# Layer 0 gate tail into the layer 1 pool mixer: early scale for the first token tile through a GpSimd power, with the gate matmuls, weight pieces and band matmuls rescheduled

A Trainium2 kernel in raw Bass, reviewed for correctness before it was run.

## The reference

~~~python
import jax, jax.numpy as jnp
from jax import lax
import numpy as np
D_MODEL = 1024
BATCH = 1
SEQ = 256
DEPTH = 2
GRID_W = 64
N_HEADS = 8
KV_HEADS = 2
HEAD_DIM = 64
Q_PER_KV = N_HEADS // KV_HEADS
AXIS_DIM = HEAD_DIM // 2
ROPE_THETA = 10000.0
Q_BLOCK = 128
Q_DIM = N_HEADS * HEAD_DIM
KV_DIM = KV_HEADS * HEAD_DIM
CONV_CH = D_MODEL // 2
CONV_WIDTH = 31
IN_PROJ_DIM = Q_DIM + 2 * KV_DIM + 2 * CONV_CH
MIX_DIM = Q_DIM + CONV_CH
POOL_WINDOWS = (2, 4, 8, 16)
POOL_GROUPS = len(POOL_WINDOWS)
POOL_GC = D_MODEL // POOL_GROUPS
FFN_DIM = 2816
N_EXPERTS = 8
TOP_K = 2
EXPERT_DIM = 3584
PLE_DIM = 256
EPS = 1e-6
kernel_name = "hybrid_attn_conv_pool_moe_encoder"
def rms_norm(x, g):
    xf = x.astype(jnp.float32)
    y = xf * lax.rsqrt(jnp.mean(xf * xf, axis=-1, keepdims=True) + EPS)
    return (y * g.astype(jnp.float32)).astype(x.dtype)
def layer_norm(x, g, b):
    xf = x.astype(jnp.float32)
    mu = jnp.mean(xf, axis=-1, keepdims=True)
    var = jnp.mean(jnp.square(xf - mu), axis=-1, keepdims=True)
    y = (xf - mu) * lax.rsqrt(var + EPS)
    return (y * g.astype(jnp.float32) + b.astype(jnp.float32)).astype(x.dtype)
def axial_rope_tables(seq):
    rows = seq // GRID_W
    r = jnp.broadcast_to(jnp.arange(rows, dtype=jnp.float32)[:, None], (rows, GRID_W)).reshape(seq)
    c = jnp.broadcast_to(jnp.arange(GRID_W, dtype=jnp.float32)[None, :], (rows, GRID_W)).reshape(seq)
    inv = ROPE_THETA ** (-jnp.arange(0, AXIS_DIM, 2, dtype=jnp.float32) / AXIS_DIM)
    ang = jnp.concatenate([r[:, None] * inv, c[:, None] * inv], axis=-1)
    return jnp.cos(ang)[None, :, None, :], jnp.sin(ang)[None, :, None, :]
def apply_rope(x, cos, sin):
    xf = x.astype(jnp.float32)
    half = HEAD_DIM // 2
    x1, x2 = xf[..., :half], xf[..., half:]
    return jnp.concatenate([x1 * cos - x2 * sin, x2 * cos + x1 * sin], axis=-1).astype(x.dtype)
def block_attention(q, k, v):
    b, s = q.shape[0], q.shape[1]
    nb = s // Q_BLOCK
    qb = q.reshape(b, nb, Q_BLOCK, KV_HEADS, Q_PER_KV, HEAD_DIM).transpose(1, 0, 2, 3, 4, 5)
    scale = HEAD_DIM ** -0.5
    def one_block(q_blk):
        sc = jnp.einsum('bqhgd,bkhd->bhgqk', q_blk, k).astype(jnp.float32) * scale
        pr = jax.nn.softmax(sc, axis=-1).astype(v.dtype)
        return jnp.einsum('bhgqk,bkhd->bqhgd', pr, v)
    out = lax.map(one_block, qb)
    return out.transpose(1, 0, 2, 3, 4, 5).reshape(b, s, Q_DIM)
def attn_conv_mixer(hn, w_in, q_g, k_g, conv_w, conv_b, cln_g, cln_b, w_out, cos, sin):
    b, s, _ = hn.shape
    proj = jnp.einsum('bsd,de->bse', hn, w_in)
    q = proj[..., :Q_DIM].reshape(b, s, N_HEADS, HEAD_DIM)
    k = proj[..., Q_DIM:Q_DIM + KV_DIM].reshape(b, s, KV_HEADS, HEAD_DIM)
    v = proj[..., Q_DIM + KV_DIM:Q_DIM + 2 * KV_DIM].reshape(b, s, KV_HEADS, HEAD_DIM)
    u = proj[..., Q_DIM + 2 * KV_DIM:]
    q = apply_rope(rms_norm(q, q_g), cos, sin)
    k = apply_rope(rms_norm(k, k_g), cos, sin)
    a_out = block_attention(q, k, v)
    u = u[..., :CONV_CH] * jax.nn.sigmoid(u[..., CONV_CH:])
    u = lax.conv_general_dilated(
        u, conv_w[:, None, :], window_strides=(1,),
        padding=[(CONV_WIDTH // 2, CONV_WIDTH // 2)],
        dimension_numbers=('NWC', 'WIO', 'NWC'),
        feature_group_count=CONV_CH) + conv_b
    c_out = jax.nn.silu(layer_norm(u, cln_g, cln_b))
    mix = jnp.concatenate([a_out, c_out], axis=-1)
    return jnp.einsum('bse,ed->bsd', mix, w_out)
def multiscale_pool_mixer(hn, pool_w, pool_scale):
    b, s, d = hn.shape
    hf = hn.astype(jnp.float32)
    cs = jnp.concatenate([jnp.zeros((b, 1, d), jnp.float32), jnp.cumsum(hf, axis=1)], axis=1)
    t = jnp.arange(s)
    outs = []
    for g, w in enumerate(POOL_WINDOWS):
        left = w // 2
        right = w - 1 - left
        lo = jnp.clip(t - left, 0, s - 1)
        hi = jnp.clip(t + right, 0, s - 1)
        seg = cs[..., g * POOL_GC:(g + 1) * POOL_GC]
        win_sum = seg[:, hi + 1] - seg[:, lo]
        cnt = (hi - lo + 1).astype(jnp.float32)[None, :, None]
        outs.append(win_sum / cnt - hf[..., g * POOL_GC:(g + 1) * POOL_GC])
    y = jnp.stack(outs, axis=2).astype(hn.dtype)
    y = jnp.einsum('bsgc,gcd->bsgd', y, pool_w).reshape(b, s, d)
    return y * pool_scale
def swiglu(h, wg, wu, wd):
    return jnp.einsum('bsf,fd->bsd', jax.nn.silu(jnp.einsum('bsd,df->bsf', h, wg)) * jnp.einsum('bsd,df->bsf', h, wu), wd)
def moe_swiglu(h, router_w, wg, wu, wd):
    logits = jnp.einsum('bsd,de->bse', h, router_w).astype(jnp.float32)
    top_v, top_i = lax.top_k(logits, TOP_K)
    top_p = jax.nn.softmax(top_v, axis=-1)
    gates = jnp.einsum('bske,bsk->bse', jax.nn.one_hot(top_i, N_EXPERTS, dtype=jnp.float32), top_p).astype(h.dtype)
    out = jnp.zeros_like(h)
    for e in range(N_EXPERTS):
        out = out + gates[..., e:e + 1] * swiglu(h, wg[e], wu[e], wd[e])
    return out
def setup_inputs(seed: int = 0) -> dict:
    key = jax.random.key(seed)
    ks = iter(jax.random.split(key, 40))
    n_even = (DEPTH + 1) // 2
    n_odd = DEPTH // 2
    f32 = jnp.float32
    def nrm(shape, scale):
        return jax.random.normal(next(ks), shape, f32) * scale
    def gain(shape):
        return 1.0 + 0.05 * jax.random.normal(next(ks), shape, f32)
    return {
        "x": nrm((BATCH, SEQ, D_MODEL), 1.0),
        "p": nrm((DEPTH, BATCH, SEQ, PLE_DIM), 1.0),
        "norm_mix": gain((DEPTH, D_MODEL)),
        "norm_ffn": gain((DEPTH, D_MODEL)),
        "w_in": nrm((n_even, D_MODEL, IN_PROJ_DIM), D_MODEL ** -0.5),
        "q_norm": gain((n_even, HEAD_DIM)),
        "k_norm": gain((n_even, HEAD_DIM)),
        "conv_w": nrm((n_even, CONV_WIDTH, CONV_CH), CONV_WIDTH ** -0.5),
        "conv_b": nrm((n_even, CONV_CH), 0.02),
        "conv_ln_g": gain((n_even, CONV_CH)),
        "conv_ln_b": nrm((n_even, CONV_CH), 0.02),
        "w_out": nrm((n_even, MIX_DIM, D_MODEL), MIX_DIM ** -0.5),
        "ffn_wg": nrm((n_even, D_MODEL, FFN_DIM), D_MODEL ** -0.5),
        "ffn_wu": nrm((n_even, D_MODEL, FFN_DIM), D_MODEL ** -0.5),
        "ffn_wd": nrm((n_even, FFN_DIM, D_MODEL), FFN_DIM ** -0.5),
        "pool_w": nrm((n_odd, POOL_GROUPS, POOL_GC, POOL_GC), POOL_GC ** -0.5),
        "pool_scale": gain((n_odd, D_MODEL)),
        "router_w": nrm((n_odd, D_MODEL, N_EXPERTS), D_MODEL ** -0.5),
        "moe_wg": nrm((n_odd, N_EXPERTS, D_MODEL, EXPERT_DIM), D_MODEL ** -0.5),
        "moe_wu": nrm((n_odd, N_EXPERTS, D_MODEL, EXPERT_DIM), D_MODEL ** -0.5),
        "moe_wd": nrm((n_odd, N_EXPERTS, EXPERT_DIM, D_MODEL), EXPERT_DIM ** -0.5),
        "ple_norm": gain((DEPTH, D_MODEL)),
        "ple_gate_w": nrm((DEPTH, D_MODEL, D_MODEL), D_MODEL ** -0.5),
        "ple_proj": nrm((DEPTH, PLE_DIM, D_MODEL), PLE_DIM ** -0.5),
    }
def reference(x, p, norm_mix, norm_ffn, w_in, q_norm, k_norm, conv_w, conv_b,
              conv_ln_g, conv_ln_b, w_out, ffn_wg, ffn_wu, ffn_wd, pool_w,
              pool_scale, router_w, moe_wg, moe_wu, moe_wd, ple_norm,
              ple_gate_w, ple_proj):
    cos, sin = axial_rope_tables(x.shape[1])
    h = x
    for i in range(DEPTH):
        j = i // 2
        hn = rms_norm(h, norm_mix[i])
        if i % 2 == 0:
            h = h + attn_conv_mixer(hn, w_in[j], q_norm[j], k_norm[j], conv_w[j], conv_b[j],
                                    conv_ln_g[j], conv_ln_b[j], w_out[j], cos, sin)
            h = h + swiglu(rms_norm(h, norm_ffn[i]), ffn_wg[j], ffn_wu[j], ffn_wd[j])
        else:
            h = h + multiscale_pool_mixer(hn, pool_w[j], pool_scale[j])
            h = h + moe_swiglu(rms_norm(h, norm_ffn[i]), router_w[j], moe_wg[j], moe_wu[j], moe_wd[j])
        gate = jax.nn.sigmoid(jnp.einsum('bsd,de->bse', rms_norm(h, ple_norm[i]), ple_gate_w[i]))
        h = h + gate * jnp.einsum('bsk,kd->bsd', p[i], ple_proj[i])
    return h
_drawn_inputs = setup_inputs
def setup_inputs(seed=0):
    import zlib
    import numpy as np
    out = dict(_drawn_inputs(seed))
    spreads = {}
    factors = {'q_norm': 5.538, 'k_norm': 8.0, 'conv_b': 2.82, 'conv_ln_b': 3.522, 'ple_norm': 2.721}
    for name, (base, spread) in spreads.items():
        noise = np.random.default_rng([zlib.crc32(name.encode()), seed]).standard_normal(out[name].shape)
        drawn = base * np.exp(spread * noise) if base else spread * noise
        out[name] = __import__('jax').numpy.asarray(drawn.astype(out[name].dtype))
    for name, factor in factors.items():
        out[name] = (out[name] * factor).astype(out[name].dtype)
    return out
~~~

## The kernel before

This version passed the check below.

Parts that the change does not touch are left out, as marked.

~~~python
import concourse.bass as bass
import numpy as np
from concourse import mybir
F32 = mybir.dt.float32
F32R = mybir.dt.float32r
I32 = mybir.dt.int32
U32 = mybir.dt.uint32
ALU = mybir.AluOpType
ACT = mybir.ActivationFunctionType
AX = mybir.AxisListType
P = 128
D = 1024
SEQ = 256
T = SEQ // P
KT = D // P
GRID_W = 64
HEADS, KV_HEADS, HEAD_DIM = 8, 2, 64
HALF = HEAD_DIM // 2
QK = (HEADS + KV_HEADS) * HEAD_DIM
CONV_CH, CONV_W = 512, 31
CT = CONV_CH // P
PAD = CONV_W // 2
POOL_WINDOWS = (2, 4, 8, 16)
FFN = 2816
NE, EF = 8, 3584
PLE = 256
EPS = 1e-6
COLS = 512
ROWS = 4
PIECE = 1024
CHUNK = 4 * PIECE
RING = 7
AHEAD = 4
FREE_AFTER = 4
NOWHERE = -1000.0
REACH = max(POOL_WINDOWS) // 2
BAND = P + REACH
C_IDENT, C_IOTA, C_MEAN, C_ONES, C_BEFORE, C_COS, C_SIN, C_TOKEN, C_ROW, C_END = 0, 128, 256, 384, 512, 640, 704, 768, 770, 778
V_GAINS, V_CONV_W = 0, 6 * KT
V_CONV_B = V_CONV_W + CT * CONV_W
V_LN_G, V_LN_B, V_ROUTER = V_CONV_B + CT, V_CONV_B + 2 * CT, V_CONV_B + 3 * CT
V_END = V_ROUTER + KT * NE
# ... lines 43 to 64 left out
DENSE = dense_chunks()
EXPERT = expert_chunks()
RAW = (1, 2, 4, 5)
SCALED = (0, 3)
SHARED = 13
PE_TAPS = tuple((3, k) for k in range(CONV_W)) + tuple((2, k) for k in range(SHARED, CONV_W))
EARLY_TAPS = tuple((c, k) for k in range(13) for c in range(2))
LATE_TAPS = tuple((c, k) for k in range(13, CONV_W) for c in range(2))
LATE_TAPS = tuple(x for n, t in enumerate(LATE_TAPS) for x in ((t,) if n % 2 or n // 2 >= SHARED else (t, (2, n // 2))))
EARLY_DIAGS = 9
ND, NX = len(DENSE), len(EXPERT)
GROUPS = EF // COLS
XP = 4 * NX
MAIN = NE - 1
ITERS = MAIN + NE
COLUMNS = 2 * NE + 1
BLOCKS = ITERS + 1
FIRST = [sum(c[3] for c in DENSE[:n]) for n in range(ND + 1)]
PB = FIRST[ND]
# ... lines 84 to 93 left out
XSLOT = [slot_of(ND + i) for i in range(NX)]
XFILL = [sum(dmas_of(m) for m in range(1, ND) if slot_of(m) == XSLOT[i]) + 1 + sum(XSLOT[q] == XSLOT[i] for q in range(i))
         for i in range(NX)]
PER = NX // RING
LAST = [(name, j, 4) for name, j in EXPERT] + [("proj1", 0, 2), ("gate1", 0, 4), ("gate1", 1, 4)]
NL = len(LAST)
LPIECE = [sum(c[2] for c in LAST[:i]) for i in range(NL + 1)]
LSLOT = [XSLOT[i % NX] for i in range(NL)]
LFILL = [sum(LSLOT[q] == LSLOT[i] for q in range(1, i + 1)) for i in range(NL)]
def last_chunk(q):
    return max(i for i in range(NL) if LPIECE[i] <= q)
def kernel_program(nc, a, out):
    def sb(name, shape, dt=F32):
        return nc.alloc_sbuf_tensor(name, shape, dt)
    def sem(name):
        return nc.alloc_semaphore(name)
# ... lines 110 to 118 left out
    misc = sb("misc", [P, 2048])
    spread = sb("spread", [P, SEQ], F32R)
    tok_of = sb("tok_of", [P, 1], U32)
    row_of = sb("row_of", [P, T, 2], U32)
    cst = sb("cst", [P, C_END])
    vec = sb("vec", [P, V_END])
    gains = vec[:, V_GAINS:V_CONV_W].rearrange("p (i k) -> p i k", k=KT)
    conv_w = vec[:, V_CONV_W:V_CONV_B].rearrange("p (c w) -> p c w", c=CT)
    conv_b, ln_g, ln_b = vec[:, V_CONV_B:V_LN_G], vec[:, V_LN_G:V_LN_B], vec[:, V_LN_B:V_ROUTER]
    rw = vec[:, V_ROUTER:V_END].rearrange("p (k e) -> p k e", k=KT)
    ss = sb("ss", [P, 6, T])
    std = sb("std", [P, 6, T])
    rstd = sb("rstd", [P, 6, T])
    ss_half = sb("ss_half", [P, T, 2])
    half_bias = sb("half_bias", [P, T])
    eps = sb("eps", [P, 1])
    unused = sb("unused", [P, 2])
    s_small = sb("s_small", [P, 64])
    qk_scale = sb("qk_scale", [P, 2 * 20])
    rw_hi = sb("rw_hi", [P, KT, NE], F32R)
    rw_lo = sb("rw_lo", [P, KT, NE], F32R)
    rt = sb("rt", [P, 160])
    idx8 = sb("idx8", [P, T, 8], U32)
    slot_tab = sb("slot_tab", [P, T, COLUMNS])
    most = sb("most", [P, 1], I32)
    slot_tab_late = sb("slot_tab_late", [P, T * NE])
    ident = cst[:, C_IDENT:C_IOTA]
    iota = cst[:, C_IOTA:C_MEAN]
    mean_mat = cst[:, C_MEAN:C_ONES]
    ones_mat = cst[:, C_ONES:C_BEFORE]
    before_mat = cst[:, C_BEFORE:C_COS]
# ... lines 150 to 202 left out
    x_rows = nc.dram_tensor("x_rows", (SEQ, D), F32, kind="Internal").ap()
    y_rows = nc.dram_tensor("y_rows", (BLOCKS * P, D), F32, kind="Internal").ap()
    Y = nc.alloc_psum_tensor("Y", [P, 4, 512], F32)
    G = nc.alloc_psum_tensor("G", [P, 4, 512], F32)
# ... lines 207 to 223 left out
    tr_done, nhi_done, nlo_done = sem("tr_done"), sem("nhi_done"), sem("nlo_done")
    qkv_copied, qk_ss, qk_std, qk_rot = sem("qkv_copied"), sem("qk_ss"), sem("qk_std"), sem("qk_rot")
    qk_tr, qk_tr_copied = sem("qk_tr"), sem("qk_tr_copied")
    sig_done, glu_done, pads_set = sem("sig_done"), sem("glu_done"), sem("pads_set")
    conv_v = [sem(f"conv_v{c}") for c in range(3)]
    diag_a, conv_mm, conv_out = sem("diag_a"), sem("conv_mm"), sem("conv_out")
    table_set, q_sq, k_sq, k_zero = sem("table_set"), sem("q_sq"), sem("k_sq"), sem("k_zero")
    sc_done, neg_done, exp_done, nrm_done = sem("sc_done"), sem("neg_done"), sem("exp_done"), sem("nrm_done")
    pt_done, pt_copied, o_done, o_hi, o_lo = sem("pt_done"), sem("pt_copied"), sem("o_done"), sem("o_hi"), sem("o_lo")
    mean_mm, cent_done, sq_done, var_mm = sem("mean_mm"), sem("cent_done"), sem("sq_done"), sem("var_mm")
    lnstd_done, lnn_done, silu_c, c_hi, c_lo = sem("lnstd_done"), sem("lnn_done"), sem("silu_c"), sem("c_hi"), sem("c_lo")
    factor_d, factor_mm, factor_out, fscaled = sem("factor_d"), sem("factor_mm"), sem("factor_out"), sem("fscaled")
    fsilu, fmul, fhi, flo = sem("fsilu"), sem("fmul"), sem("fhi"), sem("flo")
    ptok_tr, p_hi, p_lo, sig_gate, gated = sem("ptok_tr"), sem("p_hi"), sem("p_lo"), sem("sig_gate"), sem("gated")
    gate_add, half_sq, bias_set, band_scaled = sem("gate_add"), sem("half_sq"), sem("bias_set"), sem("band_scaled")
    pool_scaled, pooled = sem("pool_scaled"), sem("pooled")
    bank_done = sem("bank_done")
    rw_hi_done, rw_lo_done, logit_mm, route_v, gap_exp = sem("rw_hi_done"), sem("rw_lo_done"), sem("logit_mm"), sem("route_v"), sem("gap_exp")
    logit_out, logit_tr = sem("logit_out"), sem("logit_tr")
    mask_done, rank_mm, tabs_done = sem("mask_done"), sem("rank_mm"), sem("tabs_done")
    pick_done = sem("pick_done")
    row_step = sem("row_step")
    gath_mm, xhi_done, xlo_done = sem("gath_mm"), sem("xhi_done"), sem("xlo_done")
    xsilu, xmul = sem("xsilu"), sem("xmul")
    at_mm, at_hi, at_lo = sem("at_mm"), sem("at_hi"), sem("at_lo")
    gain_in, x_rows_in, y_rows_in = sem("gain_in"), sem("x_rows_in"), sem("y_rows_in")
    row_scaled, x_scaled = sem("row_scaled"), sem("x_scaled")
    tok_mm, tok_out, x_row_in = sem("tok_mm"), sem("tok_out"), sem("x_row_in")
    y_out, rows_made, pair_add = sem("y_out"), sem("rows_made"), sem("pair_add")
    y_zero = sem("y_zero")
    pair_in = [sem(f"pair_in{t}") for t in range(T)]
# ... lines 255 to 286 left out
    def _(sp):
# ... lines 288 to 290 left out
        for t in range(T):
            sp.dma_start(h[:, t, :], a["x"][0, t * P:(t + 1) * P, :]).then_inc(x_in[t], 16)
        def load_ab(n, first, last, done):
            dst = ring[:, slot_of(n), :].rearrange("p (k h n) -> p k h n", k=KT, h=2)
            for half in range(2):
                at = 768 + half * CONV_CH + DENSE[n][2] * 256
                sp.dma_start(dst[:, first:last, half, :], w_in[:, first:last, at:at + 256]).then_inc(done, 16)
        for s in range(4):
            load_ab(0, 2 * s, 2 * s + 2, first_in[s])
        for n, chunk in enumerate(DENSE):
# ... lines 301 to 310 left out
            load(slot_of(n), *dense_source(*chunk))
        def expert_loads(first, last, base):
            with sp.Fori(first, last) as it:
                for i, (name, j) in enumerate(EXPERT):
# ... lines 315 to 327 left out
        def last_load(i):
            src, rows, width = last_source(i)
            dst = ring[:, LSLOT[i], 0:rows * width].rearrange("p (r n) -> p r n", r=rows)
            sp.dma_start(dst, src).then_inc(last_in[LSLOT[i]] if i else slot_in[LSLOT[i]], 16)
        def last_head(done):
            for i in range(RING + 1):
                sp.wait_ge(lo_done, PB + done * XP + 4 * (i - RING + 1))
                last_load(i)
        expert_loads(0, MAIN, 0)
# ... lines 337 to 352 left out
    def _(act):
# ... lines 354 to 359 left out
        did = [0]
        def hi_upto(last):
            while did[0] <= min(last, PB - 1):
                n = did[0]
# ... lines 364 to 367 left out
                if n >= PB - 2:
                    act.wait_ge(pool_scaled, 2 + 3 * (n - PB + 2))
                off = (n - FIRST[c]) * PIECE
                filled, value = (slot_in[s], 16 * fills_of(c)) if c else (first_in[n], 32)
                hi(n, filled, value, ring[:, s, off:off + PIECE])
                did[0] += 1
            for q in range(max(did[0] - PB, 0), last - PB + 1):
                act.wait_ge(pe_piece, PB + q - AHEAD + 1)
                hi(PB + q, slot_in[XSLOT[0]], 16 * XFILL[0], ring[:, XSLOT[0], q * PIECE:(q + 1) * PIECE])
                did[0] += 1
        def norm(i):
            act.activation(std[:, i, 0:1], eps[:, 0:1], ACT.Sqrt).then_inc(warm, 1)
            act.wait_ge(warm, i + 1)
            for t in range(T):
                act.wait_ge(h_ready, T * i + t + 1) if i else act.wait_ge(x_in[t], 16)
                act.activation(tok[:, t, :], h[:, t, :], ACT.Square, accum_out=ss[:, i, t:t + 1]).then_inc(ss_done, 1)
                act.wait_ge(ss_done, T * i + t + 1)
                act.activation(std[:, i, t:t + 1], ss[:, i, t:t + 1], ACT.Sqrt, bias=eps[:, 0:1], scale=1.0 / D).then_inc(std_done, 1)
        def norm_hi(i, bank=G8):
            for k in range(KT):
                act.wait_ge(tr_done, KT * i + (k | 1) + 1)
                act.activation(xT_hi[:, k, :], bank[:, k, :], ACT.Copy, scale=gains[:, i, k:k + 1]).then_inc(nhi_done, 1)
        act.wait_ge(eps_set, 1)
        norm(0)
# ... lines 392 to 396 left out
        def diagonals(last):
            while made[0] < min(last, len(PE_TAPS)):
                c, k = PE_TAPS[made[0]]
                act.activation(diag_of(made[0]), ident, ACT.Copy, scale=conv_w[:, c, k:k + 1]).then_inc(diag_a, 1)
                made[0] += 1
        hi_upto(2 + AHEAD)
# ... lines 403 to 416 left out
        act.wait_ge(qk_ss, 1)
        act.activation(s_small[:, 20:40], s_small[:, 0:20], ACT.Sqrt, bias=eps[:, 0:1], scale=1.0 / HEAD_DIM).then_inc(qk_std, 1)
        act.activation(unused[:, 1:2], eps[:, 0:1], ACT.Sigmoid)
        hi_upto(11 + AHEAD)
# ... lines 421 to 450 left out
        act.wait_ge(conv_mm, 1)
        act.activation(conv[:, 3, :], G[:, 3, 0:SEQ], ACT.Identity, bias=conv_b[:, 3:4]).then_inc(conv_out, 1)
        act.wait_ge(cent_done, 1)
        act.activation(ln_sq, conv, ACT.Square).then_inc(sq_done, 1)
        hi_upto(14 + AHEAD)
        act.wait_ge(var_mm, 1)
        act.activation(ln_std, G[:, 1, 0:SEQ], ACT.Sqrt, bias=eps[:, 0:1]).then_inc(lnstd_done, 1)
        act.wait_ge(lnn_done, 1)
        for c in range(CT + 1):
            if c < CT:
                act.activation(ln_out[:, c, :], conv[:, c, :], ACT.Silu, bias=ln_b[:, c:c + 1], scale=ln_g[:, c:c + 1]).then_inc(silu_c, 1)
            if c:
                act.wait_ge(silu_c, c)
# ... lines 464 to 474 left out
        last_group = max(c[2] for c in DENSE if c[0] == "ffn_wg")
        act.wait_ge(std_done, T * 2)
        for i in range(2):
            for t in range(T):
# ... lines 479 to 495 left out
        def gate(gate_end):
            act.activation(unused[:, 0:1], eps[:, 0:1], ACT.Sigmoid)
            act.wait_ge(rstd_done, T * 3)
            def sigmoid(b):
                if b < 2 * T - 1:
                    act.wait_ge(bank_done, 3 * 2 + b + 1)
                else:
                    act.wait_ge(pe_piece, gate_end)
                act.activation(tok[:, b // 2, (b % 2) * 512:(b % 2 + 1) * 512], Y[:, b, :], ACT.Sigmoid,
                               scale=rstd[:, 2, b // 2:b // 2 + 1]).then_inc(sig_gate, 1)
            def square(b):
                t, c = b // 2, slice((b % 2) * 512, (b % 2 + 1) * 512)
                act.wait_ge(gate_add, b + 1)
                act.activation(tok[:, t, c], h[:, t, c], ACT.Square, accum_out=ss_half[:, t, b % 2:b % 2 + 1]).then_inc(half_sq, 1)
            sigmoid(0)
            sigmoid(1)
            square(0)
            sigmoid(2)
            sigmoid(3)
            act.activation(std[:, 3, 0:1], eps[:, 0:1], ACT.Sqrt).then_inc(warm, 1)
            act.wait_ge(warm, 4)
            square(1)
            act.wait_ge(half_sq, 2)
            act.wait_ge(bias_set, 1)
            act.activation(std[:, 3, 0:1], ss_half[:, 0, 1:2], ACT.Sqrt, bias=half_bias[:, 0:1], scale=1.0 / D).then_inc(std_done, 1)
            square(2)
            square(3)
            act.wait_ge(half_sq, 2 * T)
            act.wait_ge(bias_set, 2)
            act.activation(std[:, 3, 1:2], ss_half[:, 1, 1:2], ACT.Sqrt, bias=half_bias[:, 1:2], scale=1.0 / D).then_inc(std_done, 1)
            act.sem_inc(ss_done, T)
        g0 = [n for n in range(ND) if DENSE[n][0] == "proj0"][0]
        norm_hi(2, Y8)
        for g, c0, c1, at in pool_scale:
            act.dma_start(at, a["pool_scale"][0:1, g * 256 + c0:g * 256 + c1].broadcast_to([P, c1 - c0])).then_inc(scale_in, 16)
        act.dma_start(bands, a["bands"].rearrange("p (t g n) -> p t g n", t=T, g=4)).then_inc(band_in, 16)
        hi_upto(FIRST[g0 + 1] - 1 + AHEAD)
        norm(2)
        hi_upto(PB - 1)
        gate(FIRST[g0 + 3])
        hi_upto(PB + 1)
        norm_hi(3)
        act.activation(rw_hi[:, :, :], rw, ACT.Copy).then_inc(rw_hi_done, 1)
        hi_upto(PB - 2 + AHEAD)
        norm_hi(4)
        norm(4)
        hi_upto(PB - 1 + AHEAD)
        act.wait_ge(route_v, 1)
        act.activation(rt[:, 48:50], rt[:, 46:48], ACT.Exp).then_inc(gap_exp, 1)
        for c in range(2):
            act.activation(Y[:, c, :], cst[:, 0:512], ACT.Copy, scale=0.0)
        act.activation(unused[:, 0:1], eps[:, 0:1], ACT.Silu)
        act.dma_start(gain_row, a["ffn_gain"][0:1, :].broadcast_to([P, D])).then_inc(gain_in, 16)
        for k in range(KT):
            act.wait_ge(gath_mm, 1 + k // 4)
            ins = act.activation(xg_hi[:, k, :], xg_bank[k // 4][:, (k % 4) * P:(k % 4 + 1) * P], ACT.Copy, scale=gains[:, 4, k:k + 1])
            if k % 4 == 3:
                ins.then_inc(xhi_done, 1)
        def gathered_hi(half, value):
            act.wait_ge(gath_mm, value)
            act.activation(xg_hi[:, 4 * half:4 * half + 4, :], xg_bank[half].rearrange("p (k n) -> p k n", k=4),
                           ACT.Copy).then_inc(xhi_done, 1)
        def experts(first, last, extra):
            with act.Fori(first, last) as it:
                for q in range(XP):
                    n = q + AHEAD
                    c, nxt = (n // 4) % NX, n // XP
                    act.wait_ge(pe_piece, it * XP + (PB + q + 1))
                    if n % 4 == 0:
                        act.wait_ge(slot_in[XSLOT[c]], it * (16 * PER) + 16 * (XFILL[c] + PER * nxt))
# ... lines 566 to 630 left out
        act.activation(unused[:, 1:2], eps[:, 0:1], ACT.Sigmoid)
        act.wait_ge(rstd_done, T * 6)
        for b in range(2 * T):
            if b < 2 * T - 1:
# ... lines 635 to 637 left out
            act.activation(tok[:, b // 2, (b % 2) * 512:(b % 2 + 1) * 512], Y[:, b, :], ACT.Sigmoid,
                           scale=rstd[:, 5, b // 2:b // 2 + 1]).then_inc(sig_gate, 1)
    @block.vector
    def _(dve):
        chain = [0]
        def link(ins):
            chain[0] += 1
            ins.then_inc(chain_v, 1)
# ... lines 646 to 649 left out
        did = [0]
        def lo_upto(last):
            while did[0] <= last:
                n = did[0]
# ... lines 654 to 660 left out
                did[0] += 1
        def factor(i, t):
            dve.wait_ge(std_done, T * i + t + 1)
            dve.reciprocal(rstd[:, i, t:t + 1], std[:, i, t:t + 1]).then_inc(rstd_done, 1)
        def norm(i):
            for t in range(T):
                factor(i, t)
                dve.wait_ge(rstd_done, T * i + t + 1)
                dve.tensor_scalar(tok[:, t, :], h[:, t, :], rstd[:, i, t:t + 1], None, ALU.mult).then_inc(tok_done, 1)
        def norm_lo(i, bank=G8, first=0, last=KT):
            for k in range(first, last):
                dve.wait_ge(nhi_done, KT * i + (k | 1) + 1)
                dve.scalar_tensor_tensor(out=xT_lo[:, k, :], in0=bank[:, k, :], scalar=gains[:, i, k:k + 1],
                                         in1=xT_hi[:, k, :].bitcast(F32), op0=ALU.mult, op1=ALU.subtract).then_inc(nlo_done, 1)
        def add_rows(i, use, end):
            for t in range(T):
                dve.wait_ge(bank_done, 3 * use + 2) if t == 0 else dve.wait_ge(pe_piece, end)
                dve.tensor_tensor(h[:, t, :], h[:, t, :], Y[:, 2 * t:2 * t + 2, :].rearrange("p b n -> p (b n)"),
                                  ALU.add).then_inc(h_ready, 1)
            dve.wait_ge(h_ready, T * (i + 1))
        dve.memset(eps[:, :], EPS).then_inc(eps_set, 1)
        norm(0)
        dve.sem_inc(h_ready, T)
# ... lines 684 to 691 left out
        def tap(c, k):
            if k == 0:
                dve.tensor_scalar(conv[:, c, :], upad[:, c, 0:SEQ], conv_w[:, c, 0:1], conv_b[:, c:c + 1],
                                  ALU.mult, ALU.add).then_inc(conv_v[c], 1)
            else:
                dve.wait_ge(conv_v[c], k)
                dve.scalar_tensor_tensor(out=conv[:, c, :], in0=upad[:, c, k:k + SEQ], scalar=conv_w[:, c, k:k + 1],
                                         in1=conv[:, c, :], op0=ALU.mult, op1=ALU.add).then_inc(conv_v[c], 1)
        early, late = list(EARLY_TAPS), list(LATE_TAPS)
        def taps(todo, n):
# ... lines 702 to 710 left out
        taps(early, 2)
        def rope_of(src, heads, first):
            for m, c in ((0, 0), (1, 1), (2, 1), (3, 0)):
                ins = dve.tensor_tensor(rope[:, m, :, first:first + heads, :], src[:, :, :, c, :],
                                        table[:, :, first:first + heads, m, :], ALU.mult)
            link(ins)
        def rotated(dst, heads, first, c):
            m, op = ((0, ALU.subtract), (2, ALU.add))[c]
            return dve.tensor_tensor(dst, rope[:, m, :, first:first + heads, :], rope[:, m + 1, :, first:first + heads, :], op)
# ... lines 720 to 775 left out
        dve.wait_ge(conv_v[2], SHARED)
        dve.tensor_tensor(conv[:, 2, :], conv[:, 2, :], G[:, 2, 0:SEQ], ALU.add).then_inc(conv_v[2], 1)
        dve.wait_ge(mean_mm, 1)
        dve.tensor_tensor(conv, conv, G[:, 0, 0:SEQ].unsqueeze(1).broadcast_to([P, CT, SEQ]), ALU.subtract).then_inc(cent_done, 1)
# ... lines 780 to 791 left out
        for t in range(T):
            factor(1, t)
        dve.wait_ge(rstd_done, T * 2)
        for t in range(T):
            dve.tensor_scalar(factor_diag[:, t, :], ident, rstd[:, 1, t:t + 1], None, ALU.mult).then_inc(factor_d, 1)
        def p_low(i):
            dve.wait_ge(p_hi, i + 1)
# ... lines 799 to 801 left out
        for n in range(6, ND):
# ... lines 803 to 811 left out
            if name == "ffn_wg":
                if j:
                    dve.wait_ge(flo, j)
                dve.wait_ge(factor_out, 1)
                dve.wait_ge(pe_piece, FIRST[n + 1])
                dve.tensor_tensor(ffn_act[:, 0:pieces, :], G8[:, 0:pieces, :],
                                  factor_row.unsqueeze(1).broadcast_to([P, pieces, SEQ]), ALU.mult).then_inc(fscaled, 1)
            if name == "ffn_wu":
                b = 4 * (j % 2)
                dve.wait_ge(pe_piece, FIRST[n + 1])
                dve.wait_ge(fsilu, j + 1)
                dve.tensor_tensor(ffn_act[:, 0:pieces, :], ffn_act[:, 0:pieces, :], G8[:, 4:4 + pieces, :], ALU.mult).then_inc(fmul, 1)
                dve.wait_ge(fhi, j + 1)
                dve.tensor_tensor(mT_lo[:, b:b + pieces, :], ffn_act[:, 0:pieces, :], mT_hi[:, b:b + pieces, :].bitcast(F32),
                                  ALU.subtract).then_inc(flo, 1)
        g0 = [n for n in range(ND) if DENSE[n][0] == "proj0"][0]
        for t in range(T):
            dve.wait_ge(bank_done, 3 * 1 + 2) if t == 0 else dve.wait_ge(pe_piece, FIRST[g0])
            dve.scalar_tensor_tensor(out=h[:, t, :], in0=Y[:, 2 * t:2 * t + 2, :].rearrange("p b n -> p (b n)"),
                                     scalar=rstd[:, 1, t:t + 1], in1=h[:, t, :], op0=ALU.mult, op1=ALU.add).then_inc(h_ready, 1)
        dve.wait_ge(h_ready, T * 3)
        def gate(i):
            for b in range(2 * T):
                t, c = b // 2, slice((b % 2) * 512, (b % 2 + 1) * 512)
                dve.wait_ge(sig_gate, 2 * T * i + b + 1)
                link(dve.tensor_tensor(tok[:, t, c], tok[:, t, c], G[:, b, :], ALU.mult))
                ins = dve.tensor_tensor(h[:, t, c], h[:, t, c], tok[:, t, c], ALU.add)
                ins.then_inc(gated if i else gate_add, 1)
                if i == 0 and b % 2:
                    dve.wait_ge(half_sq, b)
                    dve.tensor_scalar(half_bias[:, t:t + 1], ss_half[:, t, 0:1], 1.0 / D, EPS, ALU.mult, ALU.add).then_inc(bias_set, 1)
        lo_upto(FIRST[g0] - 1 + AHEAD)
        norm_lo(2, Y8)
        lo_upto(FIRST[g0 + 1] - 1 + AHEAD)
        for t in range(T):
            factor(2, t)
        dve.wait_ge(scale_in, 16 * len(pool_scale))
        dve.wait_ge(slot_in[slot_of(ND - 1)], 16 * fills_of(ND - 1))
        for s in range(2):
            lo_upto(FIRST[g0 + 3] - 3 + s)
            for g, c0, c1, scale in pool_scale:
                if g // 2 == s:
                    at = ring[:, slot_of(ND - 1), g * 512:(g + 1) * 512].rearrange("p (k n) -> p k n", k=2)[:, :, c0:c1]
                    dve.tensor_tensor(at, at, scale.unsqueeze(1).broadcast_to([P, 2, c1 - c0]), ALU.mult).then_inc(pool_scaled, 1)
        lo_upto(PB - 1)
        gate(0)
        dve.wait_ge(gate_add, 2 * T)
        dve.sem_inc(h_ready, T)
        dve.wait_ge(band_in, 16)
        for t in range(T):
            factor(3, t)
            dve.wait_ge(rstd_done, T * 3 + t + 1)
            dve.tensor_scalar(bands[:, t, :, :], bands[:, t, :, :], rstd[:, 3, t:t + 1], None, ALU.mult).then_inc(band_scaled, 1)
        lo_upto(PB)
        norm_lo(3, G8, 0, KT // 2)
        lo_upto(PB + 1)
        norm_lo(3, G8, KT // 2, KT)
        dve.wait_ge(rw_hi_done, 1)
        dve.tensor_tensor(rw_lo[:, :, :], rw, rw_hi[:, :, :].bitcast(F32), ALU.subtract).then_inc(rw_lo_done, 1)
        for s in range(2):
            c = slice(s * 512, (s + 1) * 512)
            dve.wait_ge(pe_piece, PB - 1 + s)
            for t in range(T):
                dve.tensor_tensor(h[:, t, c], h[:, t, c], Y[:, 2 * t + s, :], ALU.add).then_inc(h_ready if s else pooled, 1)
        norm_lo(4)
        for t in range(T):
            factor(4, t)
        dve.wait_ge(rstd_done, T * 5)
        logit = rt[:, 0:16].rearrange("p (t e) -> p t e", t=T)
        best = rt[:, 16:32].rearrange("p (t e) -> p t e", t=T)
        idxf = rt[:, 32:36].rearrange("p (t e) -> p t e", t=T)
# ... lines 883 to 908 left out
        link(ins)
        dve.tensor_tensor(mask, hot1, hot2, ALU.add).then_inc(mask_done, 1)
        dve.wait_ge(gap_exp, 1)
        link(dve.tensor_scalar(one_more, ex, 1.0, None, ALU.add))
# ... lines 913 to 952 left out
        def gathered_lo(half, value):
            dve.wait_ge(xhi_done, value)
            dve.tensor_tensor(xg_lo[:, 4 * half:4 * half + 4, :], xg_bank[half].rearrange("p (k n) -> p k n", k=4),
                              xg_hi[:, 4 * half:4 * half + 4, :].bitcast(F32), ALU.subtract).then_inc(xlo_done, 1)
        def experts(first, last, extra):
            with dve.Fori(first, last) as it:
                for q in range(XP):
# ... lines 960 to 963 left out
                    if name == "moe_wu" and s == 3:
                        dve.wait_ge(pe_piece, it * XP + (PB + q + 1))
                        dve.wait_ge(xsilu, it * GROUPS + (j + 1))
                        dve.tensor_tensor(x_act, x_act, G[:, 1, :], ALU.mult).then_inc(xmul, 1)
                    dve.wait_ge(hi_done, it * XP + (PB + n + 1))
                    lo(PB + n, ring[:, XSLOT[c], (n % 4) * PIECE:(n % 4 + 1) * PIECE])
                    def at_low(j):
# ... lines 971 to 993 left out
        def add_pair(c, t):
# ... lines 995 to 997 left out
            dve.scalar_tensor_tensor(out=h[:, t, :], in0=tok[:, t, :], scalar=(p1, p2)[c][:, t:t + 1], in1=h[:, t, :],
                                     op0=ALU.mult, op1=ALU.add).then_inc(pair_add, 1)
        def last_expert():
            for q in range(XP):
# ... lines 1002 to 1023 left out
            for t in range(T):
                dve.wait_ge(scat_mm, t + 1)
                dve.wait_ge(pair_add, T + t + 1)
                dve.scalar_tensor_tensor(out=h[:, t, :], in0=Y[:, 2 * t:2 * t + 2, :].rearrange("p b n -> p (b n)"),
                                         scalar=last_gate[:, t:t + 1], in1=h[:, t, :], op0=ALU.mult, op1=ALU.add).then_inc(h_ready, 1)
            last(XP + AHEAD)
            norm_lo(5, Y8)
# ... lines 1031 to 1045 left out
            experts(MAIN, ITERS, 1)
            last_expert()
        gate(1)
    @block.gpsimd
    def _(pool):
        pool.memset(upad[:, :, 0:PAD], 0.0)
        pool.memset(upad[:, :, PAD + SEQ:], 0.0).then_inc(pads_set, 1)
        pool.memset(kT[:, :, :, :], 0.0).then_inc(k_zero, 1)
        pool.wait_ge(cst_in, 16)
        pool.wait_ge(qk_gain_in, 16)
        gain = qk_gain.rearrange("p (n c f) -> p n c f", c=2, f=HALF)
        for t in range(T):
            for m, (angle, c) in enumerate(((cos, 0), (sin, 1), (cos, 1), (sin, 0))):
                pool.tensor_tensor(table[:, t, :, m, :], gain[:, :, c, :],
                                   angle[:, t, :].unsqueeze(1).broadcast_to([P, QK // HEAD_DIM, HALF]), ALU.mult).then_inc(table_set, 1)
        pool.wait_ge(tabs_done, 1)
        pool.wait_ge(gain_in, 16)
        pool.wait_ge(h_ready, T * 5)
        pool.wait_ge(pooled, T)
        for t in range(T):
            pool.tensor_scalar(tok[:, t, :], h[:, t, :], rstd[:, 4, t:t + 1], None, ALU.mult).then_inc(row_scaled, 1)
        for t in range(T):
            pool.wait_ge(row_scaled, t + 1)
            pool.tensor_tensor(tok[:, t, :], tok[:, t, :], gain_row, ALU.mult).then_inc(x_scaled, 1)
        for t in range(T):
            pool.wait_ge(x_scaled, t + 1)
            pool.dma_start(x_rows[t * P:(t + 1) * P, :], tok[:, t, :]).then_inc(x_rows_in, 16)
        pool.wait_ge(x_scaled, T)
        pool.memset(y_sb, 0.0).then_inc(y_zero, 1)
        pool.wait_ge(y_zero, 1)
        pool.dma_start(y_rows[0:P, :], y_sb).then_inc(y_rows_in, 16)
# ... lines 1077 to 1105 left out
        def gather(value):
            pool.wait_ge(tok_out, value)
            pool.wait_ge(gath_mm, value + value)
            pool.indirect_dma_start(x_row, None, x_rows, bass.IndirectOffsetOnAxis(tok_of[:, 0:1], 0)).then_inc(x_row_in, 16)
        def experts(first, last, extra):
            for it in range(first, last):
                store(it, it + 1)
# ... lines 1113 to 1135 left out
    def _(pe):
        def piece(n, last):
            last.then_inc(pe_piece, 1)
        def three(dst, s_hi, s_lo, m_hi, m_lo, start, stop):
            pe.matmul(dst, s_hi, m_hi, start=start, stop=False, skip_group_check=True)
            pe.matmul(dst, s_lo, m_hi, start=False, stop=False, skip_group_check=True)
            return pe.matmul(dst, s_hi, m_lo, start=False, stop=stop, skip_group_check=True)
        def unread(bank, count):
            for _ in range(count):
                pe.matmul(bank, xT_hi[:, 0, 0:P], xT_hi[:, 0:2, :], start=True, stop=True)
        def norm(i, bank=G8):
            src = h if i in RAW else tok
            for half in range(2):
                for t in range(T):
                    if i == 4 and half == 0:
                        pe.wait_ge(pooled, t + 1)
                    elif i in RAW:
                        pe.wait_ge(h_ready, T * i + t + 1)
# ... lines 1154 to 1171 left out
        def cols_channels(n0, pieces, bank0, width, i):
# ... lines 1173 to 1185 left out
            return ins
        def rows(n, s_hi, s_lo, bank, first, last):
            pe.wait_ge(lo_done, n + 1)
            w_hi, w_lo = hi_ring[:, n % AHEAD, :], lo_ring[:, n % AHEAD, :]
# ... lines 1190 to 1196 left out
            return ins
        def bank_rows(n, tiles):
            for b in range(2 * T):
                t, c = b // 2, b % 2
# ... lines 1201 to 1249 left out
        ab_channels(10, 1, range(3, 4))
        def conv_taps(first, last):
            for n in range(first, min(last, len(PE_TAPS))):
                c, k = PE_TAPS[n]
# ... lines 1254 to 1339 left out
                pe.wait_ge(factor_out, 1)
                pe.wait_ge(flo, j + 1)
                if j == last_group:
                    b = 4 * (j % 2)
                    last_rows(FIRST[n], [(mT_hi[:, b + f, :], mT_lo[:, b + f, :]) for f in range(2)], Y)
                    continue
                for f in range(pieces):
                    b = 4 * (j % 2) + f
                    rows(FIRST[n] + f, mT_hi[:, b, :], mT_lo[:, b, :], Y, j == 0 and f == 0, False)
        def ple(first):
            pe.wait_ge(p_lo, 2)
            rows(first, pT_hi[0][:, 0], pT_lo[0][:, 0], G, True, False)
            norm(2, Y8)
            rows(first + 1, pT_hi[0][:, 1], pT_lo[0][:, 1], G, False, True)
            pe.wait_ge(nlo_done, KT * 3)
            for k in range(KT - 2):
                rows(first + 2 + k, xT_hi[:, k, :], xT_lo[:, k, :], Y, k == 0, False)
            bank_rows(first + KT, [(xT_hi[:, k, :], xT_lo[:, k, :]) for k in range(KT - 2, KT)])
        ple(FIRST[[n for n in range(ND) if DENSE[n][0] == "proj0"][0]])
        pe.wait_ge(sig_gate, 2)
        unread(Y[:, 0, :], 10)
        for t in range(T):
            pe.wait_ge(band_scaled, t + 1)
            for k in range(KT):
                ins = pe.matmul(G8[:, k, t * (SEQ - BAND):t * (SEQ - BAND) + BAND], h[:, t, k * P:(k + 1) * P], bands[:, t, k // 2, :],
                                start=(t == 0 and k % 2 == 0), stop=(t == T - 1), skip_group_check=True)
                if t == T - 1:
                    ins.then_inc(tr_done, 1)
        for s in range(2):
            n = FIRST[ND - 1] + s
            pe.wait_ge(lo_done, n + 1)
            w_hi, w_lo = piece_at(hi_ring, n, 256), piece_at(lo_ring, n, 256)
            for r in range(4):
                g, k = 2 * s + r // 2, 4 * s + r
                pe.wait_ge(nlo_done, KT * 3 + k + 1)
                for t in range(T):
                    ins = three(Y[:, 2 * t + g // 2, (g % 2) * 256:(g % 2 + 1) * 256], xT_hi[:, k, t * P:(t + 1) * P],
                                xT_lo[:, k, t * P:(t + 1) * P], w_hi[:, r, :], w_lo[:, r, :], k % 4 == 0, k % 2 == 1)
            piece(n, ins)
        norm(4)
# ... lines 1380 to 1428 left out
        def act_transposes():
            for f in range(4):
                ins = pe.transpose(G[:, 2, f * P:(f + 1) * P], x_act[:, f * P:(f + 1) * P], ident)
            return ins
        def experts(first, last, extra):
            with pe.Fori(first, last) as it:
                def transposes(j):
# ... lines 1436 to 1467 left out
        def last_head(done, gathered):
            for s in range(4):
                pe.wait_ge(lo_done, PB + done * XP + s + 1)
                if s % 2 == 0:
                    pe.wait_ge(xlo_done, 2 * gathered - 1 + s // 2)
                up_piece(0, PB + s, s).then_inc(last_piece, 1)
        def last_transposes(j):
            pe.wait_ge(last_mul, j + 1)
            if j:
                pe.wait_ge(last_at_lo, j)
            act_transposes().then_inc(last_at_mm, 1)
        def last_rows_of(q, s_hi, s_lo, bank, first, last):
            pe.wait_ge(last_lo, q - AHEAD + 1)
            w_hi, w_lo = hi_ring[:, q % AHEAD, :], lo_ring[:, q % AHEAD, :]
# ... lines 1482 to 1587 left out
_INS = ["x", "p", "w_in", "w_out", "ffn_wg", "ffn_wu", "ffn_wd", "pool_w", "pool_scale", "moe_wg", "moe_wu", "moe_wd",
        "ple_gate_w", "ple_proj"]
def kernel(**inputs):
# ... lines 1591 to 1600 left out
    a = {n[3:]: nc.dram_tensor(n, x.shape, mybir.dt.from_np(x.dtype), kind="ExternalInput").ap() for n, x in arrays.items()}
    out = nc.dram_tensor("out_0", (1, SEQ, D), F32, kind="ExternalOutput").ap()
# ... lines 1603 to 1606 left out
~~~

## The change

The change shortens the path from the layer 0 gate to the banded pooling matmuls. The norm factor of token tile 0 is finished while the second tile is still being gated: VectorE forms mean square plus eps, and GpSimd raises it to -0.5, so ScalarE needs no square root for that tile. PE can then start the tile 0 band matmuls early, and the tile 1 bands are scaled in two halves. The last three gate pieces instead of two now run bank by bank, so the split of the last pool piece moves behind the gate and the first expert pieces move further back.

~~~diff
--- before.py
+++ after.py
@@ -130,8 +130,9 @@
     std = sb("std", [P, 6, T])
     rstd = sb("rstd", [P, 6, T])
     ss_half = sb("ss_half", [P, T, 2])
     half_bias = sb("half_bias", [P, T])
+    minus_half = sb("minus_half", [P, 1])
     eps = sb("eps", [P, 1])
     unused = sb("unused", [P, 2])
     s_small = sb("s_small", [P, 64])
     qk_scale = sb("qk_scale", [P, 2 * 20])
@@ -235,9 +236,9 @@
     factor_d, factor_mm, factor_out, fscaled = sem("factor_d"), sem("factor_mm"), sem("factor_out"), sem("fscaled")
     fsilu, fmul, fhi, flo = sem("fsilu"), sem("fmul"), sem("fhi"), sem("flo")
     ptok_tr, p_hi, p_lo, sig_gate, gated = sem("ptok_tr"), sem("p_hi"), sem("p_lo"), sem("sig_gate"), sem("gated")
     gate_add, half_sq, bias_set, band_scaled = sem("gate_add"), sem("half_sq"), sem("bias_set"), sem("band_scaled")
-    pool_scaled, pooled = sem("pool_scaled"), sem("pooled")
+    pool_scaled, pooled, power_set = sem("pool_scaled"), sem("pooled"), sem("power_set")
     bank_done = sem("bank_done")
     rw_hi_done, rw_lo_done, logit_mm, route_v, gap_exp = sem("rw_hi_done"), sem("rw_lo_done"), sem("logit_mm"), sem("route_v"), sem("gap_exp")
     logit_out, logit_tr = sem("logit_out"), sem("logit_tr")
     mask_done, rank_mm, tabs_done = sem("mask_done"), sem("rank_mm"), sem("tabs_done")
@@ -510,19 +511,17 @@
             sigmoid(0)
             sigmoid(1)
             square(0)
             sigmoid(2)
+            square(1)
             sigmoid(3)
             act.activation(std[:, 3, 0:1], eps[:, 0:1], ACT.Sqrt).then_inc(warm, 1)
             act.wait_ge(warm, 4)
-            square(1)
-            act.wait_ge(half_sq, 2)
-            act.wait_ge(bias_set, 1)
-            act.activation(std[:, 3, 0:1], ss_half[:, 0, 1:2], ACT.Sqrt, bias=half_bias[:, 0:1], scale=1.0 / D).then_inc(std_done, 1)
             square(2)
             square(3)
             act.wait_ge(half_sq, 2 * T)
             act.wait_ge(bias_set, 2)
+            act.sem_inc(std_done, 1)
             act.activation(std[:, 3, 1:2], ss_half[:, 1, 1:2], ACT.Sqrt, bias=half_bias[:, 1:2], scale=1.0 / D).then_inc(std_done, 1)
             act.sem_inc(ss_done, T)
         g0 = [n for n in range(ND) if DENSE[n][0] == "proj0"][0]
         norm_hi(2, Y8)
@@ -530,11 +529,11 @@
             act.dma_start(at, a["pool_scale"][0:1, g * 256 + c0:g * 256 + c1].broadcast_to([P, c1 - c0])).then_inc(scale_in, 16)
         act.dma_start(bands, a["bands"].rearrange("p (t g n) -> p t g n", t=T, g=4)).then_inc(band_in, 16)
         hi_upto(FIRST[g0 + 1] - 1 + AHEAD)
         norm(2)
+        hi_upto(PB - 2)
+        gate(FIRST[g0 + 3])
         hi_upto(PB - 1)
-        gate(FIRST[g0 + 3])
-        hi_upto(PB + 1)
         norm_hi(3)
         act.activation(rw_hi[:, :, :], rw, ACT.Copy).then_inc(rw_hi_done, 1)
         hi_upto(PB - 2 + AHEAD)
         norm_hi(4)
@@ -836,11 +835,18 @@
                 dve.wait_ge(sig_gate, 2 * T * i + b + 1)
                 link(dve.tensor_tensor(tok[:, t, c], tok[:, t, c], G[:, b, :], ALU.mult))
                 ins = dve.tensor_tensor(h[:, t, c], h[:, t, c], tok[:, t, c], ALU.add)
                 ins.then_inc(gated if i else gate_add, 1)
-                if i == 0 and b % 2:
-                    dve.wait_ge(half_sq, b)
-                    dve.tensor_scalar(half_bias[:, t:t + 1], ss_half[:, t, 0:1], 1.0 / D, EPS, ALU.mult, ALU.add).then_inc(bias_set, 1)
+                if i == 0 and b == 2:
+                    dve.wait_ge(half_sq, 2)
+                    link(dve.tensor_scalar(half_bias[:, 0:1], ss_half[:, 0, 0:1], ss_half[:, 0, 1:2], D * EPS, ALU.add, ALU.add))
+                    dve.tensor_scalar(half_bias[:, 0:1], half_bias[:, 0:1], 1.0 / D, None, ALU.mult).then_inc(bias_set, 1)
+                if i == 0 and b == 3:
+                    dve.wait_ge(rstd_done, T * 3 + 1)
+                    dve.wait_ge(band_in, 16)
+                    dve.tensor_scalar(bands[:, 0, :, :], bands[:, 0, :, :], rstd[:, 3, 0:1], None, ALU.mult).then_inc(band_scaled, 1)
+                    dve.wait_ge(half_sq, 3)
+                    dve.tensor_scalar(half_bias[:, 1:2], ss_half[:, 1, 0:1], 1.0 / D, EPS, ALU.mult, ALU.add).then_inc(bias_set, 1)
         lo_upto(FIRST[g0] - 1 + AHEAD)
         norm_lo(2, Y8)
         lo_upto(FIRST[g0 + 1] - 1 + AHEAD)
         for t in range(T):
@@ -852,20 +858,19 @@
             for g, c0, c1, scale in pool_scale:
                 if g // 2 == s:
                     at = ring[:, slot_of(ND - 1), g * 512:(g + 1) * 512].rearrange("p (k n) -> p k n", k=2)[:, :, c0:c1]
                     dve.tensor_tensor(at, at, scale.unsqueeze(1).broadcast_to([P, 2, c1 - c0]), ALU.mult).then_inc(pool_scaled, 1)
-        lo_upto(PB - 1)
+        lo_upto(PB - 2)
         gate(0)
         dve.wait_ge(gate_add, 2 * T)
         dve.sem_inc(h_ready, T)
-        dve.wait_ge(band_in, 16)
-        for t in range(T):
-            factor(3, t)
-            dve.wait_ge(rstd_done, T * 3 + t + 1)
-            dve.tensor_scalar(bands[:, t, :, :], bands[:, t, :, :], rstd[:, 3, t:t + 1], None, ALU.mult).then_inc(band_scaled, 1)
-        lo_upto(PB)
+        dve.wait_ge(std_done, T * 4)
+        dve.reciprocal(rstd[:, 3, 1:2], std[:, 3, 1:2]).then_inc(rstd_done, 1)
+        dve.wait_ge(rstd_done, T * 4)
+        dve.tensor_scalar(bands[:, 1, 0:2, :], bands[:, 1, 0:2, :], rstd[:, 3, 1:2], None, ALU.mult).then_inc(band_scaled, 1)
+        dve.tensor_scalar(bands[:, 1, 2:4, :], bands[:, 1, 2:4, :], rstd[:, 3, 1:2], None, ALU.mult).then_inc(band_scaled, 1)
         norm_lo(3, G8, 0, KT // 2)
-        lo_upto(PB + 1)
+        lo_upto(PB - 1)
         norm_lo(3, G8, KT // 2, KT)
         dve.wait_ge(rw_hi_done, 1)
         dve.tensor_tensor(rw_lo[:, :, :], rw, rw_hi[:, :, :].bitcast(F32), ALU.subtract).then_inc(rw_lo_done, 1)
         for s in range(2):
@@ -1057,8 +1062,12 @@
         for t in range(T):
             for m, (angle, c) in enumerate(((cos, 0), (sin, 1), (cos, 1), (sin, 0))):
                 pool.tensor_tensor(table[:, t, :, m, :], gain[:, :, c, :],
                                    angle[:, t, :].unsqueeze(1).broadcast_to([P, QK // HEAD_DIM, HALF]), ALU.mult).then_inc(table_set, 1)
+        pool.memset(minus_half[:, :], -0.5).then_inc(power_set, 1)
+        pool.wait_ge(power_set, 1)
+        pool.wait_ge(bias_set, 1)
+        pool.tensor_tensor(rstd[:, 3, 0:1], half_bias[:, 0:1], minus_half[:, :], ALU.pow).then_inc(rstd_done, 1)
         pool.wait_ge(tabs_done, 1)
         pool.wait_ge(gain_in, 16)
         pool.wait_ge(h_ready, T * 5)
         pool.wait_ge(pooled, T)
@@ -1351,17 +1360,20 @@
             rows(first, pT_hi[0][:, 0], pT_lo[0][:, 0], G, True, False)
             norm(2, Y8)
             rows(first + 1, pT_hi[0][:, 1], pT_lo[0][:, 1], G, False, True)
             pe.wait_ge(nlo_done, KT * 3)
-            for k in range(KT - 2):
+            for k in range(KT - 3):
                 rows(first + 2 + k, xT_hi[:, k, :], xT_lo[:, k, :], Y, k == 0, False)
-            bank_rows(first + KT, [(xT_hi[:, k, :], xT_lo[:, k, :]) for k in range(KT - 2, KT)])
+            bank_rows(first + KT - 1, [(xT_hi[:, k, :], xT_lo[:, k, :]) for k in range(KT - 3, KT)])
         ple(FIRST[[n for n in range(ND) if DENSE[n][0] == "proj0"][0]])
         pe.wait_ge(sig_gate, 2)
-        unread(Y[:, 0, :], 10)
-        for t in range(T):
-            pe.wait_ge(band_scaled, t + 1)
+        unread(Y[:, 0, :], 4)
+        for t in range(T):
+            if t:
+                unread(Y[:, 0, :], 4)
             for k in range(KT):
+                if k in (0, KT // 2):
+                    pe.wait_ge(band_scaled, 1 + (k // 4 + 1 if t else 0))
                 ins = pe.matmul(G8[:, k, t * (SEQ - BAND):t * (SEQ - BAND) + BAND], h[:, t, k * P:(k + 1) * P], bands[:, t, k // 2, :],
                                 start=(t == 0 and k % 2 == 0), stop=(t == T - 1), skip_group_check=True)
                 if t == T - 1:
                     ins.then_inc(tr_done, 1)
~~~

## The check

The check is the build for the chip, then a run in the instruction-level simulator with its race detector on. The run must end, and the outputs must be finite and agree with the reference within bounds. The ways it can end:

A. it passes
B. a data race: two accesses to the same memory (SBUF, PSUM or DRAM) that nothing orders, a PSUM bank conflict among them
C. a semaphore race: a wait that different increments can meet, or an increment or clear that is not ordered with a wait and can change what the wait sees
D. deadlock or hang: instructions wait on each other for ever, whether the build finds the cycle, the simulator stops, or the run times out
E. NaN or inf turns up in an output or on the way
F. wrong values: finite, but they differ from the reference by more than the check allows
G. a read of memory that was never written or still holds another tile's data, or an access out of bounds
H. the build refuses the kernel: no space, an operand or instruction that the hardware rules do not allow, or a check of the builder such as low-precision accumulation
I. the chip stops the program with an error

## The review, before the run

The riskiest areas are the new cross-engine chain, the counts of shared semaphores, the four-slot piece ring, and G/Y reuse.

**Gate chain.**
- ScalarE now runs sigmoid 0, 1, square 0, sigmoid 2, square 1, sigmoid 3.
- VectorE at b=2 does `dve.wait_ge(half_sq, 2)`. This needs square(1), which needs only gate_add 2 and stands before sigmoid(3), so there is no cycle.
- `bias_set` becomes 1. GpSimd, whose earlier work is only memsets and tables, computes the power and raises `rstd_done` to 7.
- VectorE at b=3 waits for 7, then for `half_sq` 3 from square(2), which needs gate_add 3, already given. `bias_set` 2 then frees ScalarE.

**Counts.**
- `rstd_done`: 6 from norms 0 to 2, 7 from GpSimd, 8 from the explicit reciprocal. Later waits at T*5 and T*6 still match.
- Two engines now increment `rstd_done`. GpSimd's increment follows ScalarE's wait for 6 through sig_gate and bias_set, and VectorE waits for 7 before adding the eighth.
- `std_done`: 6, then `act.sem_inc(std_done, 1)` and the activation give 8. The only wait there is T*4, and nothing waits for 7.
- `band_scaled` totals 3. PE waits for 1 at t=0, then 2 and 3 at k=0 and k=4 of t=1. Matmul k uses group k//2, so groups 0–1 and 2–3 match the two halves.
- `warm`, `ss_done`, `h_ready` and `tr_done` are unchanged in total.

**h and G at the early start.**
- PE reads `h[:, 0, :]` after band_scaled 1. Both adds of tile 0 are known complete, through gate_add 2, square(1), and half_sq 2 on VectorE.
- The last read of G is the b=3 multiply, which goes through `link` before the band scaling. PE therefore overwrites G only after VectorE has finished.
- For tile 1, VectorE waits gate_add 4 first.

**Y bank 0.** Both `unread` groups write it after sig_gate 2, so sigmoid(0) has finished. The next use restarts it with start. The `xT_hi` reads precede the tr_done increments that admit norm_hi(3).

**Piece ring.**
- Let f be the first piece of the section; PB = f+12. Rows cover gate pieces f+2 to f+6, and `bank_rows` covers f+7 to f+9, which occupy three of four slots.
- The split of PB-2 = f+10 needs f+6 released, which rows do. It is therefore available before the gate.
- PB-1 needs f+7, released only in the bank pass, and both engines moved it behind the gate.
- `pool_scaled` reaches 2 and then 5 before gate(0), so neither hi piece waits on a later step.
- PE's pool step s=0 needs lo of PB-2, already made. Step s=1 needs PB-1, made after the first half of norm_lo(3), which depends only on norm_hi(3).
- Pieces PB and PB+1 on VectorE fall to the next `lo_upto`, in lines not shown. The expert loop begins at AHEAD, so up to PB+3 must already be made there.

**Numerics and initialisation.**
- (s0 + s1 + D*EPS)/D equals mean square plus eps, and power -0.5 gives the factor.
- The in-place second step follows a link. `minus_half` is written and waited for through `power_set`, as the Trainium skill's GPSIMD Engine Reference asks when cores may run apart. Here each partition is also its own.
- All operands are SBUF, so GpSimd never touches PSUM.

**Least trusted.** First, whether the builder and simulator accept `ALU.pow` in a GpSimd tensor_tensor; using a tensor exponent looks like the admitted form. Second, whether `bank_rows` is general in the number of tiles. It takes a list, and both ends of the protocol were moved consistently with three. The extra SBUF column and semaphore are tiny.

A 86%, B 3%, C 2%, D 3%, E 1%, F 1%, G 1%, H 3%, I 0%.

Forecast: A

## The result

The version passed the check. It also gave the right result on a Trainium2 chip.

## An earlier try

An earlier version of this change read memory that it had not written, or went out of bounds:

~~~text
RuntimeError: Attempt to read data for sbuf tensor std (id: 22) accessed memory that's uninitialized
~~~

From that version to this one:

~~~diff
--- before.py
+++ after.py
@@ -514,20 +514,20 @@
             sigmoid(2)
             square(1)
             sigmoid(3)
             act.activation(std[:, 3, 0:1], eps[:, 0:1], ACT.Sqrt).then_inc(warm, 1)
             act.wait_ge(warm, 4)
             square(2)
             square(3)
             act.wait_ge(half_sq, 2 * T)
             act.wait_ge(bias_set, 2)
+            act.sem_inc(std_done, 1)
             act.activation(std[:, 3, 1:2], ss_half[:, 1, 1:2], ACT.Sqrt, bias=half_bias[:, 1:2], scale=1.0 / D).then_inc(std_done, 1)
-            act.sem_inc(std_done, 1)
             act.sem_inc(ss_done, T)
         g0 = [n for n in range(ND) if DENSE[n][0] == "proj0"][0]
         norm_hi(2, Y8)
         for g, c0, c1, at in pool_scale:
             act.dma_start(at, a["pool_scale"][0:1, g * 256 + c0:g * 256 + c1].broadcast_to([P, c1 - c0])).then_inc(scale_in, 16)
         act.dma_start(bands, a["bands"].rearrange("p (t g n) -> p t g n", t=T, g=4)).then_inc(band_in, 16)
         hi_upto(FIRST[g0 + 1] - 1 + AHEAD)
         norm(2)
         hi_upto(PB - 2)
@@ -857,19 +857,19 @@
             lo_upto(FIRST[g0 + 3] - 3 + s)
             for g, c0, c1, scale in pool_scale:
                 if g // 2 == s:
                     at = ring[:, slot_of(ND - 1), g * 512:(g + 1) * 512].rearrange("p (k n) -> p k n", k=2)[:, :, c0:c1]
                     dve.tensor_tensor(at, at, scale.unsqueeze(1).broadcast_to([P, 2, c1 - c0]), ALU.mult).then_inc(pool_scaled, 1)
         lo_upto(PB - 2)
         gate(0)
         dve.wait_ge(gate_add, 2 * T)
         dve.sem_inc(h_ready, T)
-        dve.wait_ge(std_done, T * 3 + 1)
+        dve.wait_ge(std_done, T * 4)
         dve.reciprocal(rstd[:, 3, 1:2], std[:, 3, 1:2]).then_inc(rstd_done, 1)
         dve.wait_ge(rstd_done, T * 4)
         dve.tensor_scalar(bands[:, 1, 0:2, :], bands[:, 1, 0:2, :], rstd[:, 3, 1:2], None, ALU.mult).then_inc(band_scaled, 1)
         dve.tensor_scalar(bands[:, 1, 2:4, :], bands[:, 1, 2:4, :], rstd[:, 3, 1:2], None, ALU.mult).then_inc(band_scaled, 1)
         norm_lo(3, G8, 0, KT // 2)
         lo_upto(PB - 1)
         norm_lo(3, G8, KT // 2, KT)
         dve.wait_ge(rw_hi_done, 1)
         dve.tensor_tensor(rw_lo[:, :, :], rw, rw_hi[:, :, :].bitcast(F32), ALU.subtract).then_inc(rw_lo_done, 1)
~~~

## Which parts matter

Each of these was run through the same check:

- the change without its part at lines 534 to 842 (from `hi_upto(PB - 1)`) of the kernel before: failed with a data race ("RaceCondition: Single-core race (core 0) / READ(misc) without proper synchronization with prior op WRITE(misc) that updates band_in to 16, but this READ only waited on band_in >= 0. The prior op is SDMA packets on HWDGE queue of Activation (qActDynamicHW) engines 0,1,2,3,4,5,6,7,8,9,10,11,12,13,14,15 (#12 on engine 0). / Prior Instruction I-1008 : ACT DMACopy out=[dt.float32@misc_set:[[2048, 128], [1, 1088]]] in=[dt.float32@in_bands_set:[[1088, 128], [1, 1088]]] queue=qActDynamicHW mode=Copy oob_is_err=True cce_op=AluOpType.bypass single_packet=False ant")
- the change without its part at lines 856 to 867 (from `lo_upto(PB - 1)`) of the kernel before: deadlocked ("DeadlockException: Deadlock detected! / simulate(): machine quiescent with 60 timeline(s) still parked — deadlock: /   core 0 I-1048: parked on DeviceAcquire { device: Engine { engine: Activation, component: WAIT_STAGE }, role: OTHER, parts: DeviceParts { mask: 65535, mode: 0 } }")
- the change without its part at lines 1061 to 1364 (from `pool.wait_ge(tabs_done, 1)`) of the kernel before: deadlocked ("DeadlockException: Deadlock detected! / simulate(): machine quiescent with 40 timeline(s) still parked — deadlock: /   core 0 I-1063: parked on SemWait { wait: SyncWait { sync_type: semaphore, id: 184, ant_name: Some("bias_set"), wait_mode: sem_ge_imm, wait_value: Some(2), wait_reg: None }, receive_overhead_ns: 4 }")

## Why

The version holds because each early step on token tile 0 waits for a completion signal, and the steps that moved kept their order with their partners. The four failing runs shown bear on the `std_done` count, the `band_in` wait, the place of piece PB-1 and the GpSimd power.

**`std_done` as a count.** Before the gate the count is 6. The gate adds `act.sem_inc(std_done, 1)` and the increment on the square root that writes `std[:, 3, 1:2]`, which gives 8. The reciprocal waits with `dve.wait_ge(std_done, T * 4)`, so it needs both increments.

The earlier try waited for `T * 3 + 1` = 7 and issued the bare increment after the activation. It stopped on a read of uninitialized `std`. The Trainium skill's page on PSUM says that a sequencer-only instruction waits for earlier instructions to be dispatched, not finished. The bare increment could therefore make 7 before the square root had written. Later code order gave no protection. Moving the increment ahead while keeping the wait at 7 would leave the same hole by count (not run). The wait for 8 closes it in either order.

**`band_in`.** `bands` is filled by a DMA. VectorE now waits for it once, in the new gate body at b == 3, with `dve.wait_ge(band_in, 16)`. The tile 1 scalings stand later on the same engine and rely on that wait, since the old one after the gate is gone. With ScalarE's `hi_upto` reorder and VectorE's new gate body left out, the run failed with a race on `misc`: the read "only waited on band_in >= 0".

**Piece PB-1.** Both engines moved it behind the gate: `hi_upto(PB - 1)` on ScalarE and `lo_upto(PB - 1)` on VectorE. One run left out VectorE's move, together with its new tile 1 scaling after the gate; there its old `lo_upto(PB - 1)` stands before `gate(0)`. On ScalarE, `gate(FIRST[g0 + 3])` stands before `hi_upto(PB - 1)`.

VectorE then needs a split that ScalarE makes only after its gate. ScalarE's `square(0)` in that gate needs `gate_add` 1 from VectorE's gate. The run deadlocked with ScalarE parked. The message names no semaphore, and the body of `lo_upto` is left out, so this cycle is read from the code.

**The GpSimd power.** In `gate(0)` at b == 3, VectorE signals `gate_add` 4, then waits `rstd_done` 7, and only afterwards raises `bias_set` to 2. ScalarE waits for that 2 after `square(3)`. GpSimd's `tensor_tensor` with `ALU.pow` supplies the 7. With the GpSimd and PE part left out, the run parked on `bias_set` with wait value 2.

From the gate, GpSimd's power waits for `bias_set` 1, which VectorE gives at b == 2. That step needs `half_sq` 2, and `square(1)` now stands before `sigmoid(3)`. The power therefore depends on nothing from b == 3.

**PE's early matmuls.** Band matmuls of tile 0 write into every bank of G. VectorE's last read of G in the gate is the b == 3 multiply, which is linked before the scaling that raises `band_scaled` to 1. For tile 1 PE waits for 2 at k = 0 and 3 at k = 4, which match `bands[:, 1, 0:2, :]` and `bands[:, 1, 2:4, :]` through `k // 2`. Without the second wait, k = 4 to 7 could read unscaled bands (not run).

**Not settled.** No run isolates the three-piece `bank_rows`, the two `unread` groups, or the expert pieces PB and PB+1, whose new place on VectorE is in lines left out. The full pass covers them together.

## On a chip

A simulator pass leaves open whether the chip's GpSimd gives `ALU.pow` with exponent -0.5 closely enough. That it does rests on nothing shown. The result above closes it for the run made, since the version gave the right result on a Trainium2 chip.

## The review in hindsight

The review was right, and the step that the earlier try bears out is the count: "`std_done`: 6, then `act.sem_inc(std_done, 1)` and the activation give 8. The only wait there is T*4, and nothing waits for 7." The earlier try failed with a wait for 7. The review did not say why a 7 would be unsafe, namely that the bare increment can land before the activation has written.

It also followed the path through `half_sq`, `bias_set` and `rstd_done`, which the run without the GpSimd and PE part bears out. It said of PB-1 that "both engines moved it behind the gate", and the run that left out VectorE's move, with its new tile 1 scaling, deadlocked.

There is one real gap. The review never mentions `band_in`, although the change removes one wait and places another inside the gate. The run without the new gate body and the `hi_upto` reorder failed exactly there. The closing line is `dve.wait_ge(band_in, 16)` at b == 3, with both tile 1 scalings later on the same engine.

The doubt over `ALU.pow` on GpSimd was fair, since no line shown could settle it. The build and the chip run did.

## What to carry to other kernels

Where one semaphore takes both a bare sequencer increment and an increment on an engine instruction, check that a wait for the data needs both; a lower value can be met by the bare one before the data is written, in either code order, when the issuing engine does not wait for the instruction in between. When a change moves a wait for a DMA into another block, check every later reader that relied on the old one. When a step moves across a handshake on one engine, check whether its partner on the other engine must move too, because half of the move can close a cycle.
